# A change to a kernel

A Trainium2 kernel in raw Bass. Each change is traced through the code before it is run; then its result is given, and at the end why.

## The inputs

From the reference program:

~~~python
D_MODEL = 1024
BATCH = 1
SEQ = 512
DEPTH = 1
MEM_LEN = 256
POOL_WINDOWS = (2, 4, 8, 16)
POOL_GROUPS = 4
POOL_GROUP_DIM = D_MODEL // 8
POOL_DIM = POOL_GROUPS * POOL_GROUP_DIM
MLA_HEADS = 8
QK_NOPE_DIM = 128
QK_ROPE_DIM = 64
V_HEAD_DIM = 128
Q_LORA_RANK = 384
KV_LORA_RANK = 256
MLA_V_DIM = MLA_HEADS * V_HEAD_DIM
ROPE_THETA = 10000.0
Q_BLOCK = 128
XATTN_HEADS = 4
XATTN_HEAD_DIM = 128
XATTN_DIM = XATTN_HEADS * XATTN_HEAD_DIM
N_BRANCHES = 3
IN_SPLIT_SIZES = (POOL_DIM, Q_LORA_RANK, KV_LORA_RANK, QK_ROPE_DIM, XATTN_DIM, N_BRANCHES * D_MODEL)
D_IN = sum(IN_SPLIT_SIZES)
N_GROUPS = 4
EXPERTS_PER_GROUP = 8
N_EXPERTS = N_GROUPS * EXPERTS_PER_GROUP
TOP_K = 2
D_EXPERT = D_MODEL // 4
MOE_BLOCK = 128
RMS_EPS = 1e-6
NEG_INF = -1e30
DEPTH_2 = 2
HEAD_DIM = 64
A_Q_HEADS = 8
A_KV_HEADS = 2
WINDOW = 128
B_HEADS = 8
WIN_ROWS = 8
WIN_COLS = 16
QCOLS = 16
KCOLS = QCOLS + WIN_COLS
C_Q_HEADS = 8
C_KV_HEADS = 2
A_Q = A_Q_HEADS * HEAD_DIM
BRANCH_WIDTH = A_Q
def setup_inputs(seed=0):
    out = dict(first_inputs(seed))
    for name, value in second_inputs(seed + 1).items():
        if name != "x":
            out[name + "_2"] = value
    return out
def setup_inputs(seed=0):
    import zlib
    import numpy as np
    out = dict(_drawn_inputs(seed))
    spreads = {}
    factors = {'gate_b': 3.481,
     'q_norm_g': 3.494,
     'mem_norm_g': 3.924,
     'b_router_group': 5.914,
     'b_router_expert': 4.364,
     'ffn1_norm_2': 4.73,
     'mix_norm_2': 8.0,
     'sink_a_2': 8.0,
     'rpb_b_2': 6.037,
     'qnorm_c_2': 8.0,
     'knorm_c_2': 8.0,
     'ffn2_norm_2': 4.974,
     'final_norm_2': 2.728}
    for name, (base, spread) in spreads.items():
        noise = np.random.default_rng([zlib.crc32(name.encode()), seed]).standard_normal(out[name].shape)
        drawn = base * np.exp(spread * noise) if base else spread * noise
        out[name] = __import__('jax').numpy.asarray(drawn.astype(out[name].dtype))
    for name, factor in factors.items():
        out[name] = (out[name] * factor).astype(out[name].dtype)
    return out
~~~

## The kernel

This version passes the check below. Parts that the changes do not touch are left out, as marked.

~~~python
import math
from contextlib import ExitStack, contextmanager
import numpy as np
import concourse.bass as bass
from concourse import mybir
F32 = mybir.dt.float32
F32R = mybir.dt.float32r
I32 = mybir.dt.int32
ALU = mybir.AluOpType
ACT = mybir.ActivationFunctionType
AX = mybir.AxisListType
P = 128
D = 1024
DC = D // P
SEQ = 512
META = 16
L = SEQ + META
# ... lines 18 to 20 left out
N_ACC = 4
EPS = 1e-6
# ... lines 23 to 30 left out
EXPERTS = 32
# ... lines 32 to 65 left out
class Tally:
# ... lines 67 to 76 left out
    def next(self, name, k=1):
        self.n[name] = self.n.get(name, 0) + k
        return self.now(name)
# ... lines 80 to 84 left out
    def acc(self, b=None):
        if b is None:
            b, self.turn = self.turn, (self.turn + 1) % N_ACC
# ... lines 88 to 92 left out
        before = dict(self.n)
# ... lines 94 to 119 left out
LAYER_LOOP = dict(panel=188, acc0=57, acc1=52, acc2=59, acc3=78, gate=24, h=24, hid=44, layer=1, merged=8, normed=24, q=10, raw=16, squares=5,
# ... lines 121 to 129 left out
    def __init__(self, M, scores, lo, hi, turns, values, scale, mode="plain", table=None, head=None,
                 opens=False, closes=False, to=None, sink=None):
        self.M, self.scores, self.lo, self.hi, self.turns, self.values = M, scores, lo, hi, turns, values
        self.scale, self.mode, self.table, self.head = scale, mode, table, head
# ... lines 134 to 151 left out
def build(nc, mem, x, meta, positions, tables, g1, g2, tab, w8, w11, wexp, y, rows_in, rows_out):
# ... lines 153 to 157 left out
    with ctx:
        X = sb("X", [P, DC, L])
# ... lines 160 to 163 left out
        merged = sb("merged", [P, DC, L])
# ... lines 165 to 187 left out
        ps = ctx.enter_context(nc.psum_tensor("ps", [P, 2 * N_ACC, BANK], F32))
# ... lines 189 to 207 left out
        acc_full = [sem(f"acc_full{i}") for i in range(N_ACC)]
        acc_free = [sem(f"acc_free{i}") for i in range(N_ACC)]
        src_ready = sem("src_ready")
        squares = sem("squares")
# ... lines 212 to 393 left out
        def last_squares(c):
            return merged[:, c, :] if c else kb[:, 0, :]
# ... lines 396 to 399 left out
        def _(pe):
# ... lines 401 to 451 left out
            def attention(steps):
                pe.wait_ge(q_ready, T.next("q"))
                def scores(t):
# ... lines 455 to 458 left out
                    for i, (lhs, rhs, col) in enumerate(s.scores):
                        ins = pe.matmul(out[0:s.M, col:col + rhs.shape[-1]], lhs, rhs,
                                        start=col not in seen, stop=last_of[col] == i)
                        seen.add(col)
# ... lines 463 to 720 left out
            for b in range(N_ACC):
# ... lines 722 to 732 left out
            for b in range(N_ACC):
# ... lines 734 to 741 left out
            for c in range(DC):
                pe.wait_ge(squares, 2 * DC + c + 1)
                ins = pe.matmul(ps[:, 2 * b, 0:SEQ], ones, last_squares(c)[:, META:L], start=c == 0, stop=c == DC - 1)
# ... lines 745 to 771 left out
            def mixer():
                ready = normed()
                tiles = token_tiles(True)
                for kind in "abc":
# ... lines 776 to 792 left out
                    else:
                        def head_sums():
                            pe.wait_ge(squares, T.next("squares"))
# ... lines 796 to 800 left out
                        def query_sums(j):
                            pe.wait_ge(squares, T.next("squares"))
# ... lines 803 to 832 left out
            T.next("squares", 3 * DC)
# ... lines 834 to 839 left out
        def _(act):
# ... lines 841 to 845 left out
            def full(b=None):
                b, k = T.acc(b)
                act.wait_ge(acc_full[b], k)
                return b, k
# ... lines 850 to 856 left out
            def norm(n, n_squares=0, src=None, of=D, to_h=False, to=None):
                if n_squares:
                    act.wait_ge(src_ready, T.next("src"))
                    for c in range(n_squares):
                        act.activation(merged[:, c, 0:n], src(c), ACT.Square).then_inc(squares, 1)
# ... lines 862 to 867 left out
            def attention(steps):
                act_of = {}
                def exps(t):
# ... lines 871 to 874 left out
                    top, total = stat[0:s.M, 0, at:at + 1], stat[0:s.M, 1, at:at + 1]
                    out = s_sb[0:s.M, at, s.lo:s.hi + (s.sink is not None)]
                    if s.mode == "plain":
                        act.activation(out, acc_flat(b)[0:s.M, s.lo:s.hi], ACT.Exp, bias=top,
                                       scale=s.scale, accum_out=total).then_inc(acc_free[b], 1)
                    else:
                        act.activation(out, out, ACT.Exp, bias=top,
                                       accum_out=total).then_inc(exp_done, 1)
# ... lines 883 to 896 left out
            def paired_attention(pairs, shape):
                base, turned = T.now("p_max"), T.now("p_turned")
                def exp(t, h):
# ... lines 900 to 903 left out
                    top, total = top_of(t, h)[0:s.M], total_of(t, h)[0:s.M]
                    out = slot_of(shape, t, h)[0:s.M, 0:s.n + (s.sink is not None)]
                    if shape.wide:
                        act.activation(out, scores_of(shape, t, h)[0:s.M, 0:s.n], ACT.Exp, bias=top,
                                       scale=root_of(t, h)[0:s.M], accum_out=total).then_inc(p_exp, 1)
                    else:
                        act.activation(out, out, ACT.Exp, bias=top, scale=-1.0, accum_out=total).then_inc(p_exp, 1)
# ... lines 911 to 962 left out
            norm(SEQ, DC, lambda c: X[:, c, META:L], to_h=True)
# ... lines 964 to 970 left out
            act.wait_ge(src_ready, T.next("src"))
# ... lines 972 to 1007 left out
            act.drain().then_inc(h_rows_ready, 1)
# ... lines 1009 to 1054 left out
            for b in range(N_ACC):
# ... lines 1056 to 1058 left out
            def high_part(d):
                act.wait_ge(normed_chunk, T.next("normed"))
                act.activation(h_hi[:, d, :], t32[:, 2 * (d % 2), :], ACT.Copy).then_inc(normed_hi, 1)
            def sum_root():
                b, k = full()
                act.activation(as_acc(t32[:, 1, :], L), acc(b, L), ACT.Sqrt, scale=1.0 / D).then_inc(acc_free[b], 1)
            def ffn():
                for g in range(GROUPS):
# ... lines 1067 to 1071 left out
                        act.wait_ge(acc_free[b], k + 1)
                        act.activation(s_sb[:, j, 0:L], s_sb[:, j, 0:L], ACT.Silu).then_inc(silu_ready, 1)
                        last_of_panel(then=then)
                    unit(0, first=g == 0)
                    with T.loop(act, UNITS // 2 - 1, **FFN_IN):
                        unit(1)
                        unit(0)
                    unit(1)
                    unit(0, WIDE)
                    if g < GROUPS - 1:
                        with T.loop(act, 3, first=2, **FFN_OUT):
                            several(2, WIDE)
                        several(2)
                    else:
                        for d in range(DC):
                            if d == DC - 2:
                                T.turn = 0
                            last_of_panel(2 + d % 2 if d < DC - 2 else None, WIDE if d < DC - 2 else PANEL)
                            high_part(d)
            def mixer(layer):
                for kind in "abc":
                    if kind != "b":
                        at = COLUMNS["cos_" + kind][0]
                        act.dma_start(flat(cs[:, :, :]), tables[:, at:at + 2 * L]).then_inc(table_in, 16)
                    if kind == "b":
                        with T.loop(act, 2, **PAIRED_LOOP) as g:
                            for c in range(2):
                                for half in range(2):
                                    act.dma_start(aux[:, half, 0:3 * TABLE_COLS],
                                                  tab[bass.ds(layer * 8 + g * 4 + (2 * c + half), 1), :, :]
                                                  .rearrange("h p n -> (h p) n")).then_inc(tab_in[half], 16)
                                several(2)
                                T.next("raw")
                                T.acc()
                                T.acc(0)
                                several(1)
                                paired_attention(blocked_pairs(), BLOCKED_B)
                    else:
                        def head_squares(c):
                            act.wait_ge(raw_q, T.next("raw"))
                            v = t32[:, c % 3, :]
                            if c:
                                act.activation(meta_squares[:, META * (c - 1):META * c], v[:, 0:META], ACT.Square)
                            act.activation(squares_of(c), v, ACT.Square).then_inc(squares, 1)
                        def query_root(j):
                            b, k = full()
                            if j == 3:
                                act.activation(q_root[0:4 * META, 32:34], ps[0:4 * META, 2 * b, 8:10], ACT.Sqrt,
                                               bias=table("eps")[0:4 * META], scale=1.0 / 64)
                            act.activation(q_root[:, 8 * j:8 * j + 8], ps[:, 2 * b, 0:8], ACT.Sqrt,
                                           bias=table("eps"), scale=1.0 / 64).then_inc(acc_free[b], 1)
                        several(1)
                        if kind == "a":
                            sum_root()
                            several(2)
                            T.acc()
                            T.acc()
                            for j in range(1, 4):
                                several(1)
                                T.acc(ACC_O if j == 3 else None)
                            T.next("raw", 6)
                        else:
                            head_squares(0)
                            several(1)
                            head_squares(1)
                            b, k = full()
                            root(b, as_acc(k_root, L), L, 64)
                            T.acc()
                            for j in range(4):
                                several(1)
                                if j < 3:
                                    head_squares(j + 2)
                                query_root(j)
                                T.acc(ACC_O if j == 3 else None)
                            T.next("raw")
                        T.acc(ACC_O)
                        paired_attention(grouped_pairs(kind), GROUPED_A if kind == "a" else GROUPED_C)
                    merge(L, False)
                for d in range(DC):
                    last_of_panel()
# ... lines 1152 to 1161 stand in the diff
            T.next("raw", 2 * MEM_LOOP["raw"] + 1 + MLA_PAIRS * MLA_LOOP["raw"])
            with T.loop(act, LAYERS, **LAYER_LOOP) as layer:
                act.dma_start(p2[:, :], g2[bass.ds(layer, 1), :, :].rearrange("h p n -> (h p) n")).then_inc(layer_in, 16)
                ffn()
                mixer(layer)
                ffn()
            sum_root()
        @block.vector
        def _(ve):
            T = Tally()
            def full(b=None):
                b, k = T.acc(b)
                ve.wait_ge(acc_full[b], k)
                return b, k
            def skip(b=None):
                return T.acc(b)
            def settle():
                ve.drain()
            def rows(ap, n):
                return as_acc(ap, n)
            def two_parts(hi, lo, value, signal):
                ve.tensor_scalar(hi, value, 1.0, None, ALU.mult)
                settle()
                ve.tensor_tensor(lo, value, hi.bitcast(F32), ALU.subtract).then_inc(signal, 1)
            def norm_tail(n, src, gain, chunks, write):
                b, k = skip()
                ve.wait_ge(acc_free[b], k + 1)
                ve.reciprocal(t32[:, 1, 0:n], t32[:, 1, 0:n])
                settle()
                for c in range(chunks):
                    write(c, src(c), p_of(gain, c), t32[:, 1, 0:n])
            def p_of(gain, c):
                tile, at = gain
                return tile[:, at + c:at + c + 1]
            def to_parts(hi, lo, n):
                def write(c, v, g, r):
                    y = t32[:, 2 * (c % 2), 0:n]
                    ve.scalar_tensor_tensor(y, v, g, r, ALU.mult, ALU.mult)
                    settle()
                    two_parts(hi(c), lo(c), y, h_ready)
                return write
            def add_square(n, src):
                settle()
                tmp, total = t32[:, 1:2, 0:n], merged[:, 0:1, 0:n]
                ve.tensor_tensor(tmp, src, src, ALU.mult)
                settle()
                ve.tensor_tensor(total, total, tmp, ALU.add)
            def norm_of_summed(n, src, gain, write, layer=None):
                ve.drain().then_inc(sums_ready, 1)
                if layer is not None:
                    ve.wait_ge(layer_in, layer)
                norm_tail(n, src, gain, DC, write)
            def norm(n, src, gain, write, chunks=DC):
                ve.drain().then_inc(src_ready, 1)
                base = T.now("squares")
                T.next("squares", chunks)
                for c in range(1, chunks):
                    if c > 1:
                        settle()
                    ve.wait_ge(squares, base + (c + 1))
                    ins = ve.tensor_tensor(merged[:, 0, 0:n], merged[:, 0, 0:n], merged[:, c, 0:n], ALU.add)
                ins.then_inc(sums_ready, 1)
                norm_tail(n, src, gain, chunks, write)
            def sum_squares(total, tmp, parts):
                ve.tensor_tensor(total, parts[0], parts[0], ALU.mult)
                for part in parts[1:]:
                    ve.tensor_tensor(tmp, part, part, ALU.mult)
                    settle()
                    ve.tensor_tensor(total, total, tmp, ALU.add)
                    settle()
            def small_tail(b, k, r, src, gain, at, chunks):
                ve.wait_ge(acc_free[b], k + 1)
                ve.reciprocal(r, r)
                settle()
                write = to_parts(lambda c: hid_hi[:, at + c, 0:SEQ], lambda c: hid_lo[:, at + c, 0:SEQ], SEQ)
                for c in range(chunks):
                    write(c, src[:, c, 0:SEQ], p_of(gain, c), r)
            def copy(out, n, b=None):
                b, k = full(b)
                ve.tensor_copy(rows(out, n), acc(b, n)).then_inc(acc_free[b], 1)
# ... lines 1242 to 1244 left out
            def scaled_raw(out, use=None):
                scaled(out, use)
                ve.drain().then_inc(raw_q, 1)
# ... lines 1248 to 1252 left out
            def copy_raw(out, n):
                copy(out, n)
                ve.drain().then_inc(raw_q, 1)
# ... lines 1256 to 1267 left out
            def turn_sum(v, tmp, n, outs, cos=None):
                ve.tensor_tensor(v, v, cs[:, 0, 0:n] if cos is None else cos, ALU.mult)
                settle()
                for r, out in outs:
                    ve.tensor_tensor(out, v[r], tmp[r], ALU.add)
            low, high = slice(0, 64), slice(64, 128)
            def attention(steps, kind, base=0):
                def first(t):
# ... lines 1276 to 1281 left out
                    if s.mode == "plain":
                        ve.tensor_reduce(stat_max, scores[:, s.lo:s.hi], AX.X, ALU.max)
# ... lines 1284 to 1286 left out
                    ve.scalar_tensor_tensor(out[:, s.lo:s.hi], scores[:, s.lo:s.hi], s.scale, s.table,
                                            ALU.mult, ALU.add).then_inc(acc_free[b], 1)
                    settle()
                    ve.tensor_reduce(stat_max, out[:, s.lo:s.hi], AX.X, ALU.max, negate=True).then_inc(max_ready, 1)
                def second(t):
# ... lines 1292 to 1298 left out
                    total = stat[0:s.M, 1, at:at + 1]
                    ve.reciprocal(total, total)
                    settle()
                    out = s_sb[0:s.M, at, s.lo:s.hi]
                    ve.tensor_scalar(out, out, total, None, ALU.mult).then_inc(probs_ready, 1)
# ... lines 1304 to 1321 left out
            def paired_attention(pairs, shape, where, begun=None, later=None):
                scored, turned, exped, kept = T.now("p_scores"), T.now("p_turned"), T.now("p_exp"), T.now("p_spread")
                def first(t, h):
# ... lines 1325 to 1327 left out
                    if shape.wide:
                        ve.tensor_reduce(top, scores, AX.X, ALU.max, negate=True)
# ... lines 1330 to 1340 left out
                    ve.tensor_tensor_reduce(out[:, 0:s.n], scores, s.table(h), -shape.scale, least, ALU.add, ALU.min,
# ... lines 1342 to 1392 left out
            def merge(n, deep, bias, branch, into):
                with T.loop(ve, 2, **(MERGE8 if deep else MERGE4)) as i:
                    def gate(d):
                        b, k = full()
                        if bias:
                            col = G1["gate_b"] + DC * branch
                            ve.tensor_scalar(t32[:, d % 2, 0:n], acc(b, n), p1[:, bass.ds(i * 4 + (col + d), 1)], None,
                                             ALU.add).then_inc(acc_free[b], 1)
# ... lines 1401 to 1404 left out
                    def up(d, g):
# ... lines 1406 to 1414 left out
                        ve.tensor_tensor(merged[at], merged[at], tmp, ALU.add).then_inc(gate_used, 1)
# ... lines 1416 to 1426 left out
            def add_to_x(n, d, factor=1.0, cols=slice(0, L), b=None):
                b, k = full(b)
                x_d = X[:, bass.ds(d, 1), cols]
# ... lines 1430 to 1433 left out
                if factor == 1.0:
                    ve.tensor_tensor(x_d, x_d, src, ALU.add).then_inc(acc_free[b], 1)
                else:
                    ve.scalar_tensor_tensor(x_d, src, factor, x_d, ALU.mult, ALU.add).then_inc(acc_free[b], 1)
            def x_seq(c):
                return X[:, c, META:L]
            def x_all(c):
                return X[:, c, :]
            def route():
# ... lines 1443 to 1450 left out
                D = s_sb[:, 1, 0:per * EXPERTS]
# ... lines 1452 to 1463 left out
                def reduce(out, a, op):
                    ve.tensor_reduce(out, a, AX.X, op)
# ... lines 1466 to 1474 left out
                ve.tensor_tensor(lg, ps[:, 2 * b, 0:per * n].rearrange("p (t n) -> p t n", t=per),
                                 same(p1[:, G1["router_b"]:G1["router_b"] + n], n), ALU.add).then_inc(acc_free[b], 1)
# ... lines 1477 to 1481 left out
                for j in range(N_GROUPS):
# ... lines 1483 to 1485 left out
                    if j:
                        tt(e_sel, e_sel, tmp, ALU.add)
                reduce(m_e, e_sel, ALU.max)
                tt(z[:, :, N_GROUPS:], e_sel, wide4(m_e, PER_GROUP), ALU.subtract)
                ve.drain().then_inc(max_ready, 1)
                ve.wait_ge(exp_done, T.next("exp"))
                reduce(s_g, z[:, :, 0:N_GROUPS], ALU.add)
                reduce(s_e, z[:, :, N_GROUPS:], ALU.add)
# ... lines 1494 to 1500 left out
                ve.scalar_tensor_tensor(e_sel, one_1, -2.0, prob, ALU.mult, ALU.add)
# ... lines 1502 to 1510 left out
                ve.tensor_tensor(t32[:, 2, 0:per * EXPERTS], picks[:, 0:per * EXPERTS], picks[:, per * EXPERTS:], ALU.add)\
                  .then_inc(counts_ready, 1)
                tt(s_12, p_1, p_2, ALU.add)
# ... lines 1514 to 1526 left out
                for more in (2, 3):
                    ve.scalar_tensor_tensor(over, cnt, float(more * P), over, ALU.is_gt, ALU.add)
                    settle()
                ve.tensor_tensor_scan(upto, ones[:, 0:EXPERTS], over, 0.0, ALU.mult, ALU.add)
                settle()
                tt(delta, upto, over, ALU.subtract)
                ve.tensor_scalar(delta, delta, float(P), float((BASE - 1) * P), ALU.mult, ALU.add)
# ... lines 1534 to 1537 left out
                at, r = D.rearrange("p (t e) -> p t e", e=EXPERTS), ranks.rearrange("p (t e) -> p t e", e=EXPERTS)
                ve.scalar_tensor_tensor(at, r, float(P), every(delta), ALU.is_ge, ALU.mult)
                settle()
                tt(at, at, every(route_table("rows_of")), ALU.add)
                ve.tensor_tensor(D, ranks, D, ALU.add).then_inc(acc_free[b], 1)
                settle()
                two = both.rearrange("p (s n) -> p s n", s=2)
                tt(two, picks.rearrange("p (s n) -> p s n", s=2), D.unsqueeze(1).to_broadcast([P, 2, per * EXPERTS]), ALU.mult)
                reduce(rows, both.rearrange("p (s e) -> p s e", e=EXPERTS), ALU.add)
# ... lines 1547 to 1549 left out
                reduce(owner, at_most, ALU.add)
# ... lines 1551 to 1597 left out
            ve.tensor_scalar(turns, turns, big, None, ALU.add)
# ... lines 1599 to 1601 left out
            for part in (c1, c2, c3):
                ve.scalar_tensor_tensor(ang, turns, -part, ang, ALU.mult, ALU.add)
                settle()
            for out, shift in ((0, math.pi / 2), (1, 0.0)):
                ve.tensor_scalar(r, ang, shift, None, ALU.add)
# ... lines 1607 to 1609 left out
                ve.tensor_tensor(r, r, turns, ALU.add)
# ... lines 1611 to 1613 left out
                ve.tensor_tensor(r, r, turns, ALU.add)
# ... lines 1615 to 1617 left out
            ve.drain().then_inc(src_ready, 1)
            with T.loop(ve, 2, **MEM_LOOP) as g:
# ... lines 1620 to 1627 left out
                ve.drain().then_inc(q_ready, 1)
                attention(mem_steps(), "mem", g)
            copy(s_sb[:, 0, 0:SEQ], SEQ)
            ve.drain().then_inc(raw_q, 1)
# ... lines 1632 to 1635 left out
            ve.drain().then_inc(sums_ready, 1)
# ... lines 1637 to 1647 left out
            ve.tensor_tensor(qb[:, 3, 0:SEQ], qb[:, 3, 0:SEQ], t32[:, 2, 0:SEQ], ALU.add).then_inc(sums_ready, 1)
# ... lines 1649 to 1656 left out
            with T.loop(ve, MLA_PAIRS, **MLA_LOOP) as g:
# ... lines 1658 to 1664 left out
                ve.drain().then_inc(q_ready, 1)
# ... lines 1666 to 1672 left out
            for g in range(4):
# ... lines 1674 to 1678 left out
                while lag < w:
                    ve.tensor_tensor(a[:, lag:SEQ], src[:, lag:SEQ], src[:, 0:SEQ - lag], ALU.add)
# ... lines 1681 to 1701 left out
            for d in range(DC):
                add_to_x(SEQ, d, cols=slice(META, L))
                add_square(SEQ, X[:, d:d + 1, META:L])
# ... lines 1705 to 1707 left out
            ve.drain().then_inc(moe_go, 1)
# ... lines 1709 to 1740 left out
            for t in range(4):
# ... lines 1742 to 1745 left out
                ve.scalar_tensor_tensor(first, second, share[:, 4 + t:5 + t], first, ALU.mult, ALU.add).then_inc(summed, 1)
# ... lines 1747 to 1751 left out
            def next_chunk(d, gain):
                settle()
                ve.tensor_scalar(t32[:, 2 * (d % 2), :], X[:, d, :], p_of(gain, d), None, ALU.mult).then_inc(normed_chunk, 1)
# ... lines 1755 to 1757 left out
                add_square(L, X[:, d:d + 1, :])
                if d == DC - 1:
                    ve.drain().then_inc(sums_ready, 1)
                    low_part(d)
                    settle()
            def ffn(gain):
                for g in range(GROUPS):
# ... lines 1765 to 1795 left out
                    else:
                        ve.memset(merged[:, 0, :], EPS * D / P)
# ... lines 1798 to 1802 left out
            def mixer():
# ... lines 1804 to 1808 left out
                for kind in "abc":
                    if kind == "b":
                        with T.loop(ve, 2, **PAIRED_LOOP) as g:
                            for c in range(2):
# ... lines 1813 to 1819 left out
                                ve.drain().then_inc(raw_q, 1)
# ... lines 1821 to 1832 left out
                                ve.drain().then_inc(q_ready, 1)
# ... lines 1834 to 1839 left out
                        continue_with(kind)
                        continue
                    ve.wait_ge(table_in, T.next("table") * 16 + 16)
                    v_raw = aux_flat[:, 0:L]
                    def rotate(c):
                        rotated(t32[:, c % 3, :], s_sb[:, 1, 0:L], L,
                                [(slice(0, P), qb[:, c - 1, :] if c else kb[:, 0, :])],
                                turned_cos if kind == "c" and c == 0 else None)
                        settle()
                    def key_norm(b, k):
                        ve.wait_ge(acc_free[b], k + 1)
                        ve.reciprocal(k_root, k_root)
                        settle()
                        ve.tensor_tensor(kb[:, 0, :], kb[:, 0, :], k_root, ALU.mult)
                    if kind == "a":
                        use = full()
                        invert_root()
                        ve.memset(merged[:, :, :], 0.0)
                        scaled_raw(t32[:, 0, :], use)
                        scaled_raw(t32[:, 1, :])
                        scaled_raw(t32[:, 2, :])
                        rotate(0)
                        rotate(1)
                        for c in range(2, 4):
                            scaled_raw(t32[:, (c + 1) % 3, :])
                            rotate(c)
                        ve.drain().then_inc(q_ready, 1)
                        scaled_raw(v_raw)
                    else:
                        key_gain, query_gain = p2[:, G2["kn"]:G2["kn"] + 1], sinks[:, 10:11]
                        ve.tensor_scalar(rot_k, table("rot32"), key_gain, None, ALU.mult)
                        ve.tensor_scalar(rot_q, table("rot32"), query_gain, None, ALU.mult)
                        ve.tensor_scalar(turned_cos, cs[:, 0, :], key_gain, None, ALU.mult)
                        settle()
                        ve.tensor_scalar(cs[:, 0, :], cs[:, 0, :], query_gain, None, ALU.mult)
                        scaled_raw(t32[:, 0, :])
                        scaled_raw(t32[:, 1, :])
                        sums = skip()
                        rotate(0)
                        key_norm(*sums)
                        for c in range(1, 4):
                            scaled_raw(t32[:, (c + 1) % 3, :])
                            sums = skip()
                            rotate(c)
                        ve.wait_ge(acc_free[sums[0]], sums[1] + 1)
                        ve.reciprocal(q_root[:, 0:24], q_root[:, 0:24])
                        ve.drain().then_inc(q_ready, 1)
                        scaled_raw(v_raw)
                        sums = skip()
                    turned_part(t32[:, 2, :], L, ACC_O)
                    def chunks(to):
                        if to == "meta":
                            return ((slice(None), slice(O4, O4 + 4), slice(0, META)),
                                    weighted[:, 0, 0:4 * META].rearrange("p (a c) -> p a c", c=META))
                        return (slice(None), slice(O4 + to, O4 + to + 1), slice(META, L)), weighted[:, :, 0:BANK]
                    def values():
                        copy_values(ACC_O)
                        ve.drain().then_inc(q_ready, 1)
                    def last_queries():
                        turn_sum(t32[:, 1, :], t32[:, 2, :], L, [(slice(0, P), qb[:, 3, :])])
                        if kind == "c":
                            ve.wait_ge(acc_free[sums[0]], sums[1] + 1)
                            ve.reciprocal(q_root[:, 24:34], q_root[:, 24:34])
                        settle()
                        ve.tensor_copy(qm.rearrange("p (a c) -> p a c", c=META), qb[:, 0:4, 0:META]).then_inc(q_ready, 1)
                    paired_attention(grouped_pairs(kind), GROUPED_A if kind == "a" else GROUPED_C, chunks, values,
                                     last_queries)
                    continue_with(kind)
                settle()
                ve.memset(merged[:, 0, :], EPS * D / P)
                for d in range(DC):
                    add_to_x(L, d)
                    next_chunk(d, (p2, G2["ffn2"]))
            def continue_with(kind):
                merge(L, False, False, 0, kind == "c")
            both, weight = share[:, 0:DC], sinks[:, 0:DC]
            final, first = p1[:, G1["final"]:G1["final"] + DC], p1[:, G1["ffn1"]:G1["ffn1"] + DC]
            settle()
            ve.tensor_tensor(both, final, first, ALU.mult)
            ve.tensor_tensor(weight, final, final, ALU.mult)
# ... lines 1920 to 1935 stand in the diff
                gained[c] = T.next("normed")
                if c:
                    low_part(c - 1)
                ve.wait_ge(squares, T.next("squares"))
                sq = last_squares(c)
                ve.tensor_tensor(total[:, 0:META], total[:, 0:META], sq[:, 0:META], ALU.add)
                ve.scalar_tensor_tensor(total[:, META:L], sq[:, META:L], weight[:, c:c + 1], total[:, META:L], ALU.mult, ALU.add)
                settle()
            ve.drain().then_inc(sums_ready, 1)
            low_part(DC - 1)
            b, k = skip()
            ve.wait_ge(acc_free[b], k + 1)
            ve.reciprocal(last_root, last_root)
            settle()
            for c in range(DC):
                ve.scalar_tensor_tensor(X[:, c, META:L], X[:, c, META:L], final[:, c:c + 1], last_root, ALU.mult, ALU.mult)
            ve.memset(vb_flat[:, P * META_TILE:P * (META_TILE + 1)], 0.0)
            with T.loop(ve, LAYERS, **LAYER_LOOP):
                ve.wait_ge(layer_in, T.next("layer") * 16)
                ffn((p2, G2["mix"]))
                mixer()
                ffn((p2, G2["next"]))
            def write_y(c, v, g, r):
                ve.scalar_tensor_tensor(merged[:, c, 0:SEQ], v[:, META:L], g, r[:, META:L], ALU.mult, ALU.mult)\
                  .then_inc(y_ready, 1)
            norm_tail(L, x_all, (p1, G1["final2"]), DC, write_y)
        @block.gpsimd
        def _(pool):
            T = Tally()
            pool.sem_inc(lo_done, 2)
            def low_part(width):
                m = T.n.get("panel", 0)
                slot = m % 2
                pool.wait_ge(hi_done, T.next("panel"))
                cols = slice(0, width * P)
                pool.tensor_tensor(w_lo[:, slot, cols], raw[:, slot, cols], w_hi[:, slot, cols].bitcast(F32),
                                   ALU.subtract).then_inc(lo_done, 1)
            def several(n, width=PANEL):
                with T.loop(pool, n // 2, panel=2):
                    low_part(width)
                    low_part(width)
            several(PANELS_1)
            pool.wait_ge(zeros_out, 16)
            pool.wait_ge(h_rows_ready, 1)
            pool.wait_ge(rows_ready, 1)
            for t in range(4):
                for slot in range(2):
                    at = to_row[:, 4 * slot + t:4 * slot + t + 1]
                    pool.indirect_dma_start(rows_in, bass.IndirectOffsetOnAxis(at, 0), h_rows[t], None)\
                        .then_inc(rows_sent, 16)
            def e_low_part(n, p):
                pool.wait_ge(*hi_part(n, p))
                pool.tensor_tensor(e_w_lo[p], e_raw[p], e_w_hi[p].bitcast(F32), ALU.subtract)\
                    .then_inc(e_lo_down_pool, 1)
            for n in range(BLOCKS):
                e_low_part(n, 4)
            pool.wait_ge(y_row_out[0], 16 * ((BLOCKS + 1) // 2))
            pool.wait_ge(y_row_out[1], 16 * (BLOCKS // 2))
            for t in range(4):
                for slot in range(2):
                    at = to_row[:, 4 * slot + t:4 * slot + t + 1]
                    pool.indirect_dma_start(picked[slot][t], None, rows_out, bass.IndirectOffsetOnAxis(at, 0))\
                        .then_inc(picked_in[t], 16)
            with T.loop(pool, LAYERS, **LAYER_LOOP):
                for stage in range(3):
                    if stage == 1:
                        several(MIX_PANELS)
                    else:
                        with T.loop(pool, GROUPS, **GROUP_LOOP):
                            several(2 * UNITS)
                            several(DC, WIDE)
            low_part(PANEL)
            low_part(PANEL)
        @block.sync
        def _(sp):
            T = Tally()
            sp.dma_start(X[:, :, META:L], x).then_inc(const_in, 16)
            sp.dma_start(X[:, :, 0:META], meta).then_inc(const_in, 16)
            sp.dma_start(flat(qb[:, :, :])[:, 0:DC * MEM], mem).then_inc(const_in, 16)
            sp.dma_start(cs[:, 0, 0:SEQ].bitcast(I32), positions.to_broadcast([P, SEQ])).then_inc(const_in, 16)
# ... lines 2016 to 2095 left out
def constant_tables():
# ... lines 2097 to 2113 left out
    put("eps", np.full((P, 1), EPS))
# ... lines 2115 to 2120 left out
    after = np.where(p[None, :] <= p[:, None], 0, NEG)
    put("causal", np.concatenate([np.zeros((P, SEQ - P)), after], axis=1))
    before = np.where(p[None, :] >= p[:, None], 0, NEG)
# ... lines 2124 to 2138 left out
def weight_stream(a):
# ... lines 2140 to 2167 left out
    merge(w_in, gates + 2 * D, a["w_br_mem"][0], False)
# ... lines 2169 to 2178 left out
    merge(w_in, gates + D, a["w_br_mla"][0], True)
# ... lines 2180 to 2193 left out
    for l in range(LAYERS):
# ... lines 2195 to 2203 left out
        for n, kind in enumerate("abc"):
# ... lines 2205 to 2215 left out
            merge(w_in, gates + D * n, br[n] if kind == "b" else rows_of_pairs(br[n]), False)
# ... lines 2217 to 2222 left out
def expert_panels(a):
    out = []
    for e in range(EXPERTS):
# ... lines 2226 to 2228 left out
        for f in range(2):
            out.append(block_of(a["w_down_e"][0][e], f, 0, D))
# ... lines 2231 to 2238 left out
    which = []
# ... lines 2240 to 2248 left out
    which = np.concatenate(which, axis=1)
# ... lines 2250 to 2269 left out
def kernel(**inputs):
# ... lines 2271 to 2277 left out
    rows_in = nc.dram_tensor("rows_in", (ROWS, D), F32).ap()
    rows_out = nc.dram_tensor("rows_out", (ROWS, D), F32).ap()
# ... lines 2280 to 2282 left out
    return np.ascontiguousarray(y.transpose(1, 0, 2).reshape(D, SEQ).T[None])
~~~

## The check

Each version is built for the chip and then run in the instruction-level simulator with its race detector on. The run must end, and the outputs must be finite and agree with the reference within bounds. A version can fail by a data race, a semaphore race, a deadlock, NaN or inf, wrong values, a read of memory that it has not written, or a refusal by the build. The simulator fills memory that was never written with NaN and refuses most reads of bytes that still belong to an earlier tile.

## Change 1, to the kernel above

~~~diff
--- before.py
+++ after.py
@@ -1152,10 +1152,12 @@
                     high_part(d)
             act.dma_start(masks[:, :], tables[:, COLUMNS["band"][0]:COLUMNS["band"][0] + COLUMNS["band"][1]])\
                .then_inc(table_in, 16)
-            for c in range(DC):
-                if c % 2 == 0:
-                    act.wait_ge(src_ready, T.next("src"))
-                act.activation(last_squares(c), X[:, c, :], ACT.Square).then_inc(squares, 1)
+            for b in range(N_ACC):
+                act.wait_ge(src_ready, T.next("src"))
+                for c in (2 * b, 2 * b + 1):
+                    act.activation(last_squares(c), X[:, c, :], ACT.Square).then_inc(squares, 1)
+                high_part(b)
+            for c in range(N_ACC, DC):
                 high_part(c)
             b, k = full()
             root(b, last_root, SEQ, D)
@@ -1920,16 +1922,15 @@
             settle()
             ve.tensor_scalar(weight, weight, EPS, None, ALU.add)
             total = merged[:, 0, :]
+            for b in range(N_ACC):
+                full(b)
+                if b == 0:
+                    ve.memset(total[:, 0:META], EPS * D / P)
+                    ve.memset(total[:, META:L], EPS * EPS * D / P)
+                x_two = X[:, 2 * b:2 * b + 2, META:L]
+                ve.tensor_tensor(x_two, x_two, ps[:, 2 * b:2 * b + 2, :], ALU.add).then_inc(acc_free[b], 1)
+                ve.drain().then_inc(src_ready, 1)
             for c in range(DC):
-                if c % 2 == 0:
-                    b = c // 2
-                    full(b)
-                    if c == 0:
-                        ve.memset(total[:, 0:META], EPS * D / P)
-                        ve.memset(total[:, META:L], EPS * EPS * D / P)
-                    x_two = X[:, c:c + 2, META:L]
-                    ve.tensor_tensor(x_two, x_two, ps[:, c:c + 2, :], ALU.add).then_inc(acc_free[b], 1)
-                    ve.drain().then_inc(src_ready, 1)
                 h = t32[:, 2 * (c % 2), :]
                 ve.tensor_scalar(h[:, 0:META], X[:, c, 0:META], first[:, c:c + 1], None, ALU.mult)
                 ve.tensor_scalar(h[:, META:L], X[:, c, META:L], both[:, c:c + 1], None, ALU.mult).then_inc(normed_chunk, 1)
~~~

### Trace

1. Hunks in the diff's order.
 - ACT hunk: the loop over `c` becomes a loop over `b` in 0..3. Each trip does one `src_ready` wait, two Square writes into `last_squares(2b)` and `last_squares(2b+1)` with two `squares` increments, then `high_part(b)`. A tail runs `high_part(4..7)`. It touches `X`, `kb[:, 0]`, `merged[:, 1..7]`, `t32` slots 0 and 2, `h_hi`, and the semaphores `squares`, `src_ready`, `normed_chunk` and `normed_hi`.
 - DVE hunk: the four pair additions of PSUM into `X` move ahead of the chunk loop, with the two memsets of `total` at b = 0. It touches `ps` banks 0..7, `acc_full`, `acc_free`, `src_ready` and `X[:, :, META:L]`.

2. Indices of the moved DVE addition. The old text used `c:c + 2` at c = 0, 2, 4, 6, and the new one uses `2 * b:2 * b + 2` at b = 0, 1, 2, 3. Both give banks 0-1, 2-3, 4-5, 6-7 and chunks 0-1 up to 6-7. The shape is [128, 2, 512] on both sides, with one PSUM tensor input, which VectorE may read. `full(b)` with an explicit `b` is called once per accumulator, as in the old text, so the tally counts match. The later `b, k = skip()` rebinds `b`, so the leftover loop value does not matter.

3. Does ACT see finished `X`? Each trip on DVE ends in `ve.drain().then_inc(src_ready, 1)`, after the addition for that pair. ACT waits once per pair through `T.next("src")`, four in all, both before and after. Trip 0 waits for the first increment and reads chunks 0 and 1. Trip 2 waits for the third and reads chunks 4 and 5. Trip 3 waits for the fourth and reads 6 and 7. DVE can now be up to four increments ahead, but all come from one engine in order, and a value of k means that pair k-1 is drained. No other increment of `src_ready` is printed between them.

4. Deadlock question: ACT's trip b now holds `high_part(b)`, which waits for `normed_chunk`, and DVE gives the first of those only after all four additions. Do the additions need anything from ACT? The printed lines wait only in `full(b)`, on PE's `acc_full`. PE's squares loop, `pe.wait_ge(squares, 2 * DC + c + 1)`, stands after the two `for b in range(N_ACC)` loops. The bodies of those loops are left out. On the printed order PE fills the accumulators before it waits for a square, so the additions can finish.

5. The chunk loop by hand.
 - c = 0: DVE writes `t32` slot 0, increments `normed_chunk` and waits for square 0. ACT gave squares 0 and 1 before `high_part(0)`, so this passes.
 - c = 1: DVE writes slot 2, then `low_part(0)` needs ACT's `high_part(0)`, whose chunk is ready. Square 1 already exists.
 - c = 2: chunk 2 goes into slot 0; `low_part(1)` needs `high_part(1)`. ACT reaches it after `src_ready` 2 and squares 2 and 3, none of which awaits DVE's loop. Square 2 is present.
 - c = 3: `low_part(2)` needs `high_part(2)`, behind squares 4 and 5, which need `src_ready` 3, already given.
 - c = 4: `low_part(3)` needs `high_part(3)`, behind squares 6 and 7 and `src_ready` 4. Also given.
 - c = 5..7: `low_part(4..6)` meets the tail `high_part(4..6)`. The final `low_part(7)` meets `high_part(7)`, for which DVE published its chunk at c = 7.
 Every wait points to something earlier; no cycle forms.

6. Is the order of `T.next("normed")` on ACT still chunk order? The calls are d = 0, 1, 2, 3 and then 4, 5, 6, 7. `high_part` reads `t32[:, 2 * (d % 2), :]`, the slot DVE used for that same chunk, and writes `h_hi[:, d, :]`. Values agree.

7. Can DVE overwrite a `t32` slot too early? Slot 0 is rewritten at c = 2. At c = 1 DVE ran `low_part(0)`; its body is left out, but `gained[c]` records the count for it and it needs `h_hi` of chunk 0, hence ACT's read of slot 0 is over. The `settle()` ending each trip separates DVE's own read from its next write. The old drain inside even trips is gone, yet that closing `settle()` stands there for c = 2, 4 and 6, and for c = 0 the b = 3 drain is directly in front.

8. `X` read on DVE after its own write: the Trainium skill's Vector page warns that consecutive DVE instructions do not make a read-after-write safe. Chunk c = 0 reads `X[:, 0, META:L]` after four drains; chunk 7 was written before the last drain. The memsets of `total` at b = 0 are also drained before the first accumulation. Successive additions touch different chunks.

9. Earlier squares: ACT may now write `merged[:, 2..7]` before DVE has consumed chunk 1. Does anything live there? `total` is `merged[:, 0]`, and square 0 goes to `kb[:, 0]`, so eight squares occupy separate rows. Each write still stands behind the same `src_ready` number, hence the same `acc_full[b]`, as before. The old chain also passed through DVE's chunk work, but of `merged` DVE there touches only `merged[:, 0]` and the squares already made. No printed reader of an older row loses its cover.

10. PE side. Squares can arrive sooner, so could PE's sum matmul into `ps[:, 2 * b, 0:SEQ]` overlap a DVE addition of its own bank? The PSUM page of the Trainium skill makes an overlap in one bank and quadrant an error. Which `b`, and the free wait, are in lines left out. For accumulator 0, the first square implies `src_ready` 1, whose drain follows the read of banks 0-1. For any other one, the old code's first square equally came ahead of that addition, so an explicit free wait had to exist; the same increment `acc_free[b]` still follows the read. That cover is unchanged.

11. Reuse of `X` at the end: DVE scales `X[:, c, META:L]` after waiting for `acc_free` from ACT's root, which ACT issues after all eight squares, and DVE has itself waited for each square. `h_hi` writes come no earlier than before, since `normed_chunk` 1 now follows all four additions.

12. Weighing: the counts of `src`, `squares`, `normed` and the accumulators are preserved, values are the same and no cycle was found. The riskiest new access is ACT's square run ahead of DVE, reading `X[:, 6:8]` and writing `merged[:, 6:8]`; `ve.drain().then_inc(src_ready, 1)` after each pair closes it. The leftover doubt is the unprinted PE loop bodies. The forecast is a pass.

Verdict before the run: it passes the check (chance of passing: 92 in 100).

### Result

The version passed the check. It also gave the right result on a Trainium2 chip.

## Why change 1 passed

A near version failed with a data race:

~~~text
RaceCondition: Single-core race (core 0)
READ(merged) without proper synchronization with prior op WRITE(merged) which is DVE instruction #1002, but this READ is only synchronized with DVE instructions through #1001.
Prior Instruction I-18526 : DVE Memset out=[dt.float32@merged_set:[[4224, 128], [1, 16]]] mode=Const constant=923154365 
Current Instruction I-18531 : DVE TensorTensor wait:S[squares]>=17 out=[dt.float32@merged_set:[[4224, 128], [1, 16]]] in=[dt.float32@merged_set:[[4224, 128], [1, 16]], dt.float32@kb_set:[[1056, 128], [1, 16]]] op=AluOpType.add 
~~~

From that version to this one:

~~~diff
--- before.py
+++ after.py
@@ -1925,9 +1925,10 @@
             for b in range(N_ACC):
                 full(b)
+                if b == 0:
+                    ve.memset(total[:, 0:META], EPS * D / P)
+                    ve.memset(total[:, META:L], EPS * EPS * D / P)
                 x_two = X[:, 2 * b:2 * b + 2, META:L]
                 ve.tensor_tensor(x_two, x_two, ps[:, 2 * b:2 * b + 2, :], ALU.add).then_inc(acc_free[b], 1)
                 ve.drain().then_inc(src_ready, 1)
-            ve.memset(total[:, 0:META], EPS * D / P)
-            ve.memset(total[:, META:L], EPS * EPS * D / P)
             for c in range(DC):
                 h = t32[:, 2 * (c % 2), :]
~~~

The easiest place to break it is `total`, whose first 16 columns DVE sets with `ve.memset(total[:, 0:META], EPS * D / P)` and later reads in the c = 0 trip with `ve.tensor_tensor(total[:, 0:META], total[:, 0:META], sq[:, 0:META], ALU.add)`. Both run on DVE, and the Trainium skill's Vector page says that the automatic DRAIN after each DVE op does not make a same-engine read-after-write safe. That flush is not the explicit `ve.drain()` of this kernel.

Here the memsets stand at b = 0, before that trip's `ve.drain().then_inc(src_ready, 1)`. The drains of b = 1, 2 and 3 follow too, so both writes are complete before the chunk loop.

The near version put the memsets after the last of those drains. In trip c = 0 there is no `settle()` before the first addition, and `ve.wait_ge(squares, T.next("squares"))` waits on ACT's square, which is ordered only after DVE's earlier drain. The message fits: the Memset on `merged`, instruction #1002, is followed by the TensorTensor with `wait:S[squares]>=17`, synchronised only through #1001. Its [1,16] pattern is `total[:, 0:META]`, and its other input is `kb`, which is `last_squares(0)`.

On ACT's side, the four `src_ready` waits match four drained additions, and `high_part(0)` to `high_part(3)` come in chunk order. From b = 1 on, squares 2b and 2b + 1 stand on ACT behind `high_part(b - 1)`, so they need chunk b - 1 from the chunk loop. DVE publishes that chunk before it waits for either square, so no cycle forms.

The trace in hindsight. The forecast was right. Step 8 decided it: it noted that the b = 0 memsets are drained before the first accumulation, which is exactly what the near version lacked. Steps 4 and 5 reach the right answer on deadlock, with one false reason in step 5.

Step 5 is false where it says that none of `src_ready` 2 and squares 2 and 3 awaits DVE's loop: ACT issues those squares after `high_part(0)`, which waits for the `normed_chunk` of DVE's trip c = 0. The wait points to an earlier trip, so its conclusion stands. Step 9 overstates the run-ahead: squares 6 and 7 stand behind `high_part(2)`, whose chunk DVE publishes only after its trip c = 1, so `merged[:, 6]` and `merged[:, 7]` cannot be written before DVE has consumed chunk 1.

Step 12 ranked ACT's run-ahead as the riskiest access, while the near run shows `total` was the tighter spot.

Step 4 assumed the left-out PE loop bodies need nothing from the squares. Step 7 leaned on the left-out body of `low_part`, and step 10 inferred a free wait in left-out PE lines. The pass settles these for the simulator, and the chip run gave the right result.

To carry over. When DVE work is hoisted out of a loop together with its drains, check that every write left between the last drain and the first DVE read of it still has a drain or a wait that covers it; a wait on another engine's semaphore covers only what that engine was itself ordered after.
